# A change to a kernel

A Trainium2 kernel in Tile. Each change is traced through the code before it is run; then its result is given, and at the end why.

## The inputs

From the reference program:

~~~python
D_MODEL = 1024
BATCH = 1
SEQ = 1024
DEPTH = 2
GRID_W = 64
CTX_LEN = 256
HEAD_DIM = 64
MIX_HEADS = D_MODEL // HEAD_DIM
A_Q_HEADS = MIX_HEADS // 2
A_KV_HEADS = A_Q_HEADS // 4
B_Q_HEADS = MIX_HEADS - A_Q_HEADS
B_KV_HEADS = B_Q_HEADS // 4
WINDOW = 128
BLOCK = 128
NA_ROWS = 8
NA_COLS = 16
NA_QCOLS = 16
NA_KCOLS = NA_QCOLS + NA_COLS
C_HEADS = D_MODEL // (2 * HEAD_DIM)
C_V_DIM = 2 * HEAD_DIM
D_FF = 4 * D_MODEL
ROPE_THETA = 10000.0
EPS = 1e-6
A_QW = A_Q_HEADS * HEAD_DIM
A_KVW = A_KV_HEADS * HEAD_DIM
B_QW = B_Q_HEADS * HEAD_DIM
B_KVW = B_KV_HEADS * HEAD_DIM
EVEN_WIDTHS = (A_QW, A_KVW, A_KVW, B_QW, B_KVW, B_KVW)
EVEN_IN = A_QW + 2 * A_KVW + B_QW + 2 * B_KVW
EVEN_OUT = A_QW + B_QW
C_QKW = C_HEADS * 2 * HEAD_DIM
C_VW = C_HEADS * C_V_DIM
ODD_IN = 2 * C_QKW + C_VW
kernel_name = 'hybrid_dit_window_natten_diffattn'
_drawn_inputs = setup_inputs
def setup_inputs(seed: int = 0) -> dict:
    key = jax.random.key(seed)
    ks = jax.random.split(key, 22)
    n_even = (DEPTH + 1) // 2
    n_odd = DEPTH // 2
    def nrm(k, shape, s):
        return jax.random.normal(k, shape, jnp.float32) * s
    return {
        'x': nrm(ks[0], (BATCH, SEQ, D_MODEL), 1.0),
        'c': nrm(ks[1], (BATCH, D_MODEL), 1.0),
        'ctx': nrm(ks[2], (BATCH, CTX_LEN, D_MODEL), 1.0),
        'c_ctx': nrm(ks[3], (D_MODEL,), 1.0),
        'ada_w': nrm(ks[4], (DEPTH, D_MODEL, 6 * D_MODEL), 0.5 * D_MODEL ** -0.5),
        'ada_b': nrm(ks[5], (DEPTH, 6 * D_MODEL), 0.01),
        'norm1_g': 1.0 + nrm(ks[6], (DEPTH, D_MODEL), 0.05),
        'norm2_g': 1.0 + nrm(ks[7], (DEPTH, D_MODEL), 0.05),
        'even_w_in': nrm(ks[8], (n_even, D_MODEL, EVEN_IN), D_MODEL ** -0.5),
        'even_w_out': nrm(ks[9], (n_even, EVEN_OUT, D_MODEL), EVEN_OUT ** -0.5),
        'a_sink': nrm(ks[10], (n_even, A_Q_HEADS), 0.5),
        'b_rpb': nrm(ks[11], (n_even, B_Q_HEADS, 2 * NA_ROWS - 1, 2 * NA_COLS - 1), 0.1),
        'odd_w_in': nrm(ks[12], (n_odd, D_MODEL, ODD_IN), D_MODEL ** -0.5),
        'odd_w_out': nrm(ks[13], (n_odd, C_VW, D_MODEL), C_VW ** -0.5),
        'lam_q1': nrm(ks[14], (n_odd, HEAD_DIM), 0.1),
        'lam_k1': nrm(ks[15], (n_odd, HEAD_DIM), 0.1),
        'lam_q2': nrm(ks[16], (n_odd, HEAD_DIM), 0.1),
        'lam_k2': nrm(ks[17], (n_odd, HEAD_DIM), 0.1),
        'subln_g': 1.0 + nrm(ks[18], (n_odd, C_V_DIM), 0.05),
        'mlp_w1': nrm(ks[19], (DEPTH, D_MODEL, D_FF), D_MODEL ** -0.5),
        'mlp_w2': nrm(ks[20], (DEPTH, D_FF, D_MODEL), D_FF ** -0.5),
        'final_g': 1.0 + nrm(ks[21], (D_MODEL,), 0.05),
    }
def setup_inputs(seed=0):
    import zlib
    import numpy as np
    out = dict(_drawn_inputs(seed))
    spreads = {}
    factors = {'norm1_g': 6.887,
     'a_sink': 8.0,
     'b_rpb': 8.0,
     'lam_q1': 64.0,
     'lam_k1': 3.922,
     'lam_q2': 4.345,
     'subln_g': 7.004}
    for name, (base, spread) in spreads.items():
        noise = np.random.default_rng([zlib.crc32(name.encode()), seed]).standard_normal(out[name].shape)
        drawn = base * np.exp(spread * noise) if base else spread * noise
        out[name] = jnp.asarray(drawn.astype(out[name].dtype))
    for name, factor in factors.items():
        out[name] = (out[name] * factor).astype(out[name].dtype)
    return out
~~~

## The kernel

This version passes the check below. Parts that the changes do not touch are left out, as marked.

~~~python
import math
from contextlib import ExitStack
import numpy as np
import concourse.bass as bass
import concourse.tile as tile
from concourse import mybir
from concourse.masks import make_identity
from concourse._compat import with_exitstack
F32 = mybir.dt.float32
F32R = mybir.dt.float32r
AF = mybir.ActivationFunctionType
OP = mybir.AluOpType
AX = mybir.AxisListType
PSUM = bass.MemoryType.PSUM
DRAM = bass.MemoryType.DRAM
P = 128
D = 1024
NX = 1024
NC = 256
NT = NX + NC
KC = D // P
NFF = 32
EPS = 1e-6
BIG = 1e30
TILES = [(0, 512), (512, 512), (1024, 256)]
# ... lines 26 to 32 stand in the diff
SKEW2 = 1
COMB = 0
SHUF = [(i + 16) % 32 for i in range(32)]
def f32(ap):
    return ap.bitcast(F32)
class Pool:
    def __init__(self, tc, name, bufs=1, **kw):
        self.bufs = bufs if isinstance(bufs, dict) else {"": bufs}
        kw.setdefault("reuse_waits", "tile")
        if kw.get("space") == DRAM:
            del kw["reuse_waits"]
        self.cm = tc.tile_pool(name=name, bufs=1, **kw)
    def __enter__(self):
        self.pool = self.cm.__enter__()
        return self
    def __exit__(self, *a):
        return self.cm.__exit__(*a)
    def tile(self, shape, dtype, name, tag=None):
        tag = tag or name
        return self.pool.tile(shape, dtype, name=name, tag=tag, bufs=self.bufs.get(tag, self.bufs.get("", 1)))
@with_exitstack
def body(ctx: ExitStack, tc: tile.TileContext, ap):
    nc = tc.nc
    act, dve, pool, pe, sp = nc.scalar, nc.vector, nc.gpsimd, nc.tensor, nc.sync
    const = ctx.enter_context(Pool(tc, "const", 1))
# ... lines 58 to 67 stand in the diff
    ones = const.tile([P, P], F32, name="ones")
    pool.memset(ones, 1.0)
    mhalf = const.tile([P, 8], F32, name="mhalf")
    pool.memset(mhalf, -0.5)
    zero = const.tile([P, 1], F32, name="zero")
    pool.memset(zero, 0.0)
    def col_const(name, shape):
        t = const.tile(shape, F32, name=name)
        sp.dma_start(t, ap[name])
        return t
    cc = col_const("cc", [P, KC, 2])
    adab = col_const("ada_b", [P, 2, 48])
    n1g = col_const("norm1_g", [P, 2, KC])
    n2g = col_const("norm2_g", [P, 2, KC])
    subg = col_const("subln_g", [P, 1])
    sil = const.tile([P, KC, 32], F32, name="sil")
    pool.memset(sil, 0.0)
    se = small.tile([P, KC, 2], F32, name="se")
    act.activation(se, cc, AF.Exp, scale=-1.0)
    dve.tensor_scalar(se, se, 1.0, None, op0=OP.add)
    dve.reciprocal(se, se)
    dve.tensor_tensor(sil[:, :, 0:2], cc, se, op=OP.mult)
# ... lines 90 to 99 stand in the diff
                    "(k p) n -> p k n", p=P
                ),
            )
            for g in range(4):
                pe.matmul(
                    acc[32 * g : 32 * g + 32, :256],
                    lhsT=sil[:, half * 4 + g, :],
                    rhs=w[:, g, :],
                    start=(half == 0),
                    stop=(half == 1),
                    tile_position=(0, 32 * g),
                )
        sb = small.tile([P, 256], F32, name="adas")
        act.copy(sb, acc[:, :256])
        for b in range(2):
            pe.transpose(acc[:, 256 + b * P : 256 + b * P + P], sb[:, b * P : b * P + P], ident)
        red = small.tile([P, 2, 2], F32, name="adar")
        dve.tensor_reduce(
            red,
            acc[:, 256:512].rearrange("p (b g c) -> p b c g", b=2, g=4)[:, :, 0:2, :],
            axis=AX.X,
            op=OP.add,
        )
        dve.tensor_tensor(
            ada[layer][:, 2 * j : 2 * j + 2, :],
            red,
            adab[:, layer, 2 * j : 2 * j + 2].unsqueeze(2).to_broadcast([P, 2, 2]),
            op=OP.add,
        )
    def ada_gs(layer, gs, g, c0):
        dve.scalar_tensor_tensor(
            gs,
            ada[layer][:, c0 : c0 + KC, :],
            1.0,
            g[:, layer, :].unsqueeze(2).to_broadcast([P, KC, 2]),
            op0=OP.add,
            op1=OP.mult,
        )
    def wload(src, shape):
        st = wp.tile([P, 1024], F32, name="wst", tag="st")
        sp.dma_start(st, src)
        wh = wp.tile([P, 1024], F32R, name="wh", tag="wh")
        wl = wp.tile([P, 1024], F32R, name="wl", tag="wl")
        act.copy(wh, st)
        dve.tensor_tensor(wl, st, f32(wh), op=OP.subtract)
        return [w.rearrange("p (a b) -> p a b", b=shape) for w in (wh, wl)]
    def mm3(out, wh, wl, xh, xl, first, last):
        pe.matmul(out, lhsT=wh, rhs=xh, start=first, stop=False)
        pe.matmul(out, lhsT=wh, rhs=xl, start=False, stop=False)
        pe.matmul(out, lhsT=wl, rhs=xh, start=False, stop=last)
    def rstd_cols(ssq, nb):
        m = small.tile([P, 4], F32, name="ms")
        dve.tensor_scalar(m[:, :nb], ssq, 1.0 / D, EPS, op0=OP.mult, op1=OP.add)
# ... lines 153 to 155 left out
    def bcast(r, nb, psp, tag, sbp):
        dg = sbp.tile([P, 4, P], F32, name="dg", tag="tmp")
        for j in range(nb):
            dve.tensor_scalar(dg[:, j, :], ident, r[:, j : j + 1], None, op0=OP.mult)
        ps = psp.tile([P, 512], F32, name="rbp", tag=tag)
# ... lines 161 to 163 left out
        rb = sbp.tile([P, 512], F32, name="rb", tag="rb")
        act.copy(rb[:, : nb * P], ps[:, : nb * P])
        return rb
    def stats(h, w, psp, tag, sbp):
        nb = w // P
        acc = sbp.tile([P, 512], F32, name="sqa", tag="tmp")
        for k in range(KC):
            dst = acc if k == 0 else sbp.tile([P, 512], F32, name="sq", tag="tmp")
            act.activation(dst[:, :w], h[:, k, :w], AF.Square)
            if k:
                dve.tensor_tensor(acc[:, :w], acc[:, :w], dst[:, :w], op=OP.add)
        ps = psp.tile([P, 512], F32, name="sqt", tag=tag)
# ... lines 176 to 182 left out
    def modulate(t, h, rb, gs, layer, s0, y, sbp):
        w = TILES[t][1]
        c = 1 if t == 2 else 0
        yh, yl = y
        for k in range(KC):
            z = sbp.tile([P, 512], F32, name="z", tag="tmp")
            sh = ada[layer][:, s0 + k, c : c + 1]
            dve.scalar_tensor_tensor(
                z[:, :w], h[:, k, :w], gs[:, k, c : c + 1], rb[:, :w], op0=OP.mult, op1=OP.mult
            )
            act.activation(yh[:, k, :w], z[:, :w], AF.Identity, bias=sh)
            dve.scalar_tensor_tensor(
                yl[:, k, :w], z[:, :w], sh, f32(yh[:, k, :w]), op0=OP.add, op1=OP.subtract
            )
    def split(src, w, sbp):
        hi = sbp.tile([P, 512], F32R, name="hi", tag="tmp")
        lo = sbp.tile([P, 512], F32R, name="lo", tag="tmp")
        act.copy(hi[:, :w], src[:, :w])
        dve.tensor_tensor(lo[:, :w], src[:, :w], f32(hi[:, :w]), op=OP.subtract)
        return hi, lo
    def rope(ps, t, scale, tabs, sbp, grid=False):
        a, w = TILES[t]
        q = sbp.tile([P, 512], F32, name="q", tag="tmp")
# ... lines 206 to 216 left out
        cosT, sinT = tabs
        s = sbp.tile([P, 512], F32, name="s", tag="tmp")
        dve.stream_shuffle(s, q, mask=SHUF)
        pool.tensor_tensor(s, s, sinT[:, a : a + w], op=OP.mult)
        dve.tensor_tensor(q, q, cosT[:, a : a + w], op=OP.mult)
        r = sbp.tile([P, 512], F32, name="r", tag="tmp")
        dve.tensor_tensor(r, q, s, op=OP.add)
        return r
    def new_y(pl, t):
        w = TILES[t][1]
        return (
            pl.tile([P, KC, w], F32R, name=f"yh{t}"),
            pl.tile([P, KC, w], F32R, name=f"yl{t}"),
        )
    def proj(psp, W, y, w):
        ps = psp.tile([P, 512], F32, name="pj", tag="mm")
        for k in range(KC):
            mm3(ps[:, :w], W[0][:, k, :], W[1][:, k, :], y[0][:, k, :w], y[1][:, k, :w], k == 0, k == KC - 1)
        return ps
    def vproj(psp, Ws, y, b):
        ps = psp.tile([P, 512], F32, name="pv", tag="mm")
        sl = slice(b * P, b * P + P)
        for k in range(KC):
            wh, wl = (w[:, k % 4, :] for w in Ws[k // 4])
            yh, yl = y[0][:, k, sl], y[1][:, k, sl]
            pe.matmul(ps[:, :256], lhsT=yh, rhs=wh, start=(k == 0), stop=False)
# ... lines 243 to 251 stand in the diff
            for t in tiles:
                w = TILES[t][1]
                for i in range(GRP):
                    ps = proj(psp, W1[i], y[t], w)
                    r = sbp.tile([P, 512], F32, name="r", tag="tmp")
                    act.activation(r[:, :w], ps[:, :w], AF.Relu)
                    s = sbp.tile([P, 512], F32, name="s", tag="tmp")
                    dve.tensor_tensor(s[:, :w], r[:, :w], r[:, :w], op=OP.mult)
                    ah = sbp.tile([P, 512], F32R, name="ah")
                    al = sbp.tile([P, 512], F32R, name="al")
                    act.copy(ah[:, :w], s[:, :w])
                    dve.tensor_tensor(al[:, :w], s[:, :w], f32(ah[:, :w]), op=OP.subtract)
                    a[t, i] = (ah, al)
            for t in tiles:
                w = TILES[t][1]
                c = 1 if t == 2 else 0
                for blk in range(KC):
                    ps = psp.tile([P, 512], F32, name="m2", tag="mm")
                    for i in range(GRP):
                        ah, al = a[t, i]
                        mm3(
                            ps[:, :w],
                            W2[i][0][:, blk, :],
                            W2[i][1][:, blk, :],
                            ah[:, :w],
                            al[:, :w],
                            i == 0,
                            i == GRP - 1,
                        )
                    dve.scalar_tensor_tensor(
                        h[t][:, blk, :w],
                        ps[:, :w],
                        ada[layer][:, 40 + blk, c : c + 1],
                        h[t][:, blk, :w],
# ... lines 286 to 302 stand in the diff
        rb = bcast(r, w // P, psp, "mm", sbp)
        modulate(t, h, rb, gs, layer, s0, y, sbp)
    kst_pool = Pool(tc, "kst", 1)
# ... lines 306 to 322 stand in the diff
                act.activation(junk, xt, AF.Square, accum_out=ssq[:, j : j + 1])
                for half in range(2):
                    ps = ps0.tile([P, 512], F32, name="xtp", tag="aux")
# ... lines 326 to 373 stand in the diff
    with Pool(tc, "p1", {"": 1, "q": 6, "p": 8, "pT": 3, "bt": 5, "bm": 2, "nmask": 1}) as p1, Pool(tc, "ps1", {"sa": 2, "sc": 2, "pt": 2, "pv": 1, "mx": 1}, space=PSUM) as ps1:
        wmask = p1.tile([P, 384], F32, name="wmask")
        sp.dma_start(wmask, ap["wmask"])
        nsink = p1.tile([P, 8], F32, name="nsink")
        sp.dma_start(nsink, ap["a_sink"][:].unsqueeze(0).to_broadcast([P, 8]))
        dve.tensor_scalar(nsink, nsink, -1.0, None, op0=OP.mult)
        vna = p1.tile([P, 4, 4, P], F32, name="vna")
        for m in range(4):
            for rr in range(4):
                sp.dma_start(
# ... lines 384 to 397 stand in the diff
                out.append(two)
            return out
        def unit(g, q, qsel, band, nband, bias, vband, odst):
# ... lines 401 to 404 left out
            for i, hh in enumerate(HEAD_ORDER):
# ... lines 406 to 409 left out
                if band is not None:
                    S = ps1.tile([P, 512], F32, name="sa")
# ... lines 412 to 416 left out
                S = ps1.tile([P, 512], F32, name="sc")
                pe.matmul(S[:, :256], lhsT=qh, rhs=kst[g][:, NX:NT], start=True, stop=False)
                pe.matmul(S[:, :256], lhsT=ql, rhs=kst[g][:, NX:NT], start=False, stop=True)
# ... lines 420 to 447 left out
            pv = ps1.tile([P, 256], F32, name="pvp", tag="pv")
            vs = vband + [vt[:, 8 + j, g * 64 : g * 64 + 64] for j in range(2)]
            for ci, v in enumerate(vs):
                pt = ps1.tile([P, 512], F32, name="pt", tag="pt")
                for i in range(4):
                    pe.transpose(pt[:, i * P : i * P + P], prob[i][:, ci * P : ci * P + P], ident)
                pT = p1.tile([P, 512], F32, name="pT")
                act.copy(pT, pt)
                for s in range(2):
                    pe.matmul(
                        pv[64 * s : 64 * s + 64, :],
                        lhsT=v,
                        rhs=pT[:, 256 * s : 256 * s + 256],
# ... lines 461 to 464 left out
            for c in range(2):
                oh, ol, shp = odst(c)
                src = shp(pv[:, c * P : c * P + P])
                act.copy(oh, src)
                dve.tensor_tensor(ol, src, f32(oh), op=OP.subtract)
        fill = [(0, j) for j in range(8, 24)] + [(1, j) for j in range(24)]
        def filler():
            if fill:
                i, j = fill.pop(0)
                ada_piece(i, j, ps1, "mx")
# ... lines 475 to 489 stand in the diff
                    dve.scalar_tensor_tensor(
                        hc[:, :w],
                        ps[:, :w],
                        ada[0][:, 16 + blk, c : c + 1],
                        hc[:, :w],
# ... lines 495 to 504 stand in the diff
                    g,
                    q,
                    lambda x, j=j: x[:, j * P : j * P + P],
# ... lines 508 to 511 left out
                    lambda c, oh=oh, ol=ol, j=j: (
                        oh[:, c, j * P : j * P + P],
                        ol[:, c, j * P : j * P + P],
# ... lines 515 to 517 left out
                filler()
        out_proj0([2])
        for t in range(2):
# ... lines 521 to 527 stand in the diff
                    n = (b1 - b0) * P
                    qc = nb * P - a
                    oh, ol = oc[t, g]
                    unit(
# ... lines 532 to 537 left out
                        [vt[:, b, g * 64 : g * 64 + 64] for b in range(b0, b1)],
                        lambda c, oh=oh, ol=ol, qc=qc: (oh[:, c, qc : qc + P], ol[:, c, qc : qc + P], lambda x: x),
                    )
                    filler()
            nmask = p1.tile([P, 3, 384], F32, name="nmask")
# ... lines 543 to 549 stand in the diff
                    sp.dma_start(bt, ap["rpb"][4 * (g - 2) + hh, :, 4 - 4 * t : 16 - 4 * t, :])
                    rp.append(bt)
                for m in range(4):
                    k3 = kst[g][:, 0:NX].rearrange("p (r c) -> p r c", c=64)
                    c0 = NA_COL0[m]
                    sft = 16 + c0 - 16 * m
                    def bias(hh, m=m, rp=rp, sft=sft, nmask=nmask):
                        bm = p1.tile([P, 12, 32], F32, name="bm")
                        mm = nmask[:, (0 if m == 0 else 2 if m == 3 else 1), :]
                        pool.tensor_tensor(
                            bm,
                            mm.rearrange("p (r c) -> p r c", c=32),
# ... lines 562 to 565 left out
                    oh, ol = oc[t, g]
                    def odst(c, oh=oh, ol=ol, m=m):
                        v = lambda x: x[:, c, :].rearrange("p (i j) -> p i j", j=64)[:, :, 16 * m : 16 * m + 16]
                        return v(oh), v(ol), lambda x: x.rearrange("p (i j) -> p i j", j=16)
# ... lines 570 to 580 left out
            if t == 1:
                while fill:
                    filler()
# ... lines 584 to 596 stand in the diff
    hp.__enter__()
    yp.__enter__()
    psm = Pool(tc, "psm", 8, space=PSUM)
    psm.__enter__()
    h = {t: load_h(hp, t) for t in (2, 0, 1)}
    y = {t: new_y(yp, t) for t in (0, 2, 1)}
    pm = Pool(tc, "pm", MLP_BUFS)
    pm.__enter__()
    yn = {}
    def norm1(t):
        a, w = TILES[t]
# ... lines 608 to 617 stand in the diff
        sinT = p3.tile([P, NX], F32, name="sinT")
        sp.dma_start(cosT, ap["cosT"])
        sp.dma_start(sinT, ap["sinT"])
        for quart in range(4):
            Ws = [wload(ap["odd_v"][quart, i], 256) for i in range(2)]
            for b in range(10):
                t = 0 if b < 4 else (1 if b < 8 else 2)
# ... lines 625 to 631 stand in the diff
                for t in tiles:
                    a, w = TILES[t]
# ... lines 634 to 649 stand in the diff
        ld = p4.tile([P, 2], F32, name="ld")
        for i in range(2):
            dve.tensor_tensor(lv[:, 2 * i, :], lv[:, 2 * i, :], lv[:, 2 * i + 1, :], op=OP.mult)
            dve.tensor_reduce(ld[:, i : i + 1], lv[:, 2 * i, :], axis=AX.X, op=OP.add)
        act.activation(ld, ld, AF.Exp)
        nlam = p4.tile([P, 1], F32, name="nlam")
        dve.tensor_tensor(nlam, ld[:, 1:2], ld[:, 0:1], op=OP.subtract)
        dve.tensor_scalar(nlam, nlam, -LAM_INIT, None, op0=OP.add)
        gcol = p4.tile([P, 1], F32, name="gcol")
        dve.tensor_scalar(gcol, subg, 1.0 - LAM_INIT, None, op0=OP.mult)
        def out_proj_blk(t, blk):
# ... lines 661 to 673 stand in the diff
            pr = []
            for m in range(2):
                p = p4.tile([P, NT], F32, name="p")
                m3 = small.tile([P, 3], F32, name="m3")
                for ci, (c0, cw) in enumerate(((0, 512), (512, 512), (1024, 256))):
                    S = ps4.tile([P, 512], F32, name="s")
                    for n in range(2):
                        pe.matmul(
                            S[:, :cw],
                            lhsT=q[n][:, m, sl],
                            rhs=kt[:, m, c0 : c0 + cw],
# ... lines 685 to 699 left out
                act.activation(p, p, AF.Exp, bias=nm, scale=-1.0, accum_out=s2[:, m : m + 1])
                pr.append(p)
            return sl, s2, pr
        def stage_b(t, hd, v, sl, s2, pr):
            kap = small.tile([P, 1], F32, name="kap")
            dve.reciprocal(kap, s2[:, 1:2])
            dve.scalar_tensor_tensor(kap, kap, nlam, s2[:, 0:1], op0=OP.mult, op1=OP.mult)
            if COMB == 0:
                dve.scalar_tensor_tensor(pr[0], pr[1], kap, pr[0], op0=OP.mult, op1=OP.add)
            elif COMB == 1:
                act.activation(pr[1], pr[1], AF.Copy, scale=kap)
                pool.tensor_tensor(pr[0], pr[0], pr[1], op=OP.add)
            else:
                dve.tensor_scalar(pr[1], pr[1], kap, None, op0=OP.mult)
                pool.tensor_tensor(pr[0], pr[0], pr[1], op=OP.add)
            pv = ps4.tile([P, P], F32, name="pv", tag="pv")
            for c0, cn in ((0, 4), (4, 4), (8, 2)):
                pt = ps4.tile([P, 512], F32, name="pt", tag="pt")
                for j in range(cn):
                    c = c0 + j
                    pe.transpose(pt[:, j * P : j * P + P], pr[0][:, c * P : c * P + P], ident)
                pT = p4.tile([P, 512], F32, name="pT")
                act.copy(pT[:, : cn * P], pt[:, : cn * P])
                for j in range(cn):
                    c = c0 + j
                    pe.matmul(
                        pv, lhsT=pT[:, j * P : j * P + P], rhs=v[:, c, :], start=(c == 0), stop=(c == 9)
                    )
            return t, hd, sl, s2, pv
        def stage_c(t, hd, sl, s2, pv):
            sq = p4.tile([P, P], F32, name="sq")
            ss = small.tile([P, 1], F32, name="ss")
            act.activation(sq, pv, AF.Square, accum_out=ss)
            e = small.tile([P, 1], F32, name="e")
            dve.tensor_scalar(e, s2[:, 0:1], s2[:, 0:1], EPS, op0=OP.mult, op1=OP.mult)
# ... lines 735 to 737 left out
            o = p4.tile([P, P], F32, name="o")
            dve.tensor_scalar(o, pv, r, None, op0=OP.mult)
            ot = ps4.tile([P, 512], F32, name="ot", tag="pt")
            pe.transpose(ot[:, :P], o, ident)
            oh, ol = oc[t, hd]
            act.activation(oh[:, sl], ot[:, :P], AF.Copy, scale=gcol)
            dve.scalar_tensor_tensor(
                ol[:, sl], ot[:, :P], gcol, f32(oh[:, sl]), op0=OP.mult, op1=OP.subtract
# ... lines 746 to 754 left out
        for t in range(2):
            a = TILES[t][0]
            for hd in range(8):
                oc[t, hd] = tuple(op_.tile([P, 512], F32R, name=n) for n in ("oh", "ol"))
                kt = p4.tile([P, 2, NT], F32R, name="kt")
# ... lines 760 to 775 stand in the diff
                        out_proj_blk(0, hd)
            if t == 1:
                while pending or pend2:
                    push(None)
        for blk in range(KC):
            out_proj_blk(1, blk)
    o_cm.__exit__(None, None, None)
    hp = Pool(tc, "hp1", 1)
    yp = Pool(tc, "yp1", 1)
    psm = Pool(tc, "psm1", 8, space=PSUM)
    pm = Pool(tc, "pm1", MLP_BUFS)
    for x in (hp, yp, psm, pm):
        x.__enter__()
    h = {t: load_h(hp, t) for t in range(2)}
    y = {t: new_y(yp, t) for t in range(2)}
    p6 = Pool(tc, "p6", {"": 2, "fg": 1})
    p6.__enter__()
    fg = p6.tile([P, D], F32, name="fg")
    sp.dma_start(fg, ap["final_g"][:].unsqueeze(0).to_broadcast([P, D]))
    def final(t):
        for j in range(4):
            ss = small.tile([P, 2], F32, name="fss")
            pss = []
            for half in range(2):
                ps = psm.tile([P, 512], F32, name="ft", tag="mm")
                pss.append(ps)
                for k in range(4):
                    pe.transpose(ps[:, k * P : k * P + P], h[t][:, half * 4 + k, j * P : j * P + P], ident)
                sq = p6.tile([P, 512], F32, name="fsq")
                act.activation(sq, ps, AF.Square, accum_out=ss[:, half : half + 1])
            s1 = small.tile([P, 1], F32, name="fs1")
            dve.tensor_tensor(s1, ss[:, 0:1], ss[:, 1:2], op=OP.add)
            r = rstd_cols(s1, 1)
            o = p6.tile([P, D], F32, name="fo")
            for half in range(2):
                sl = slice(half * 512, half * 512 + 512)
# ... lines 812 to 819 stand in the diff
    t = np.arange(NX)
    row = (t // 64).astype(np.float32)
    col = (t % 64).astype(np.float32)
    inv = (np.float32(10000.0) ** (-np.arange(16, dtype=np.float32) / np.float32(16))).astype(np.float32)
# ... lines 824 to 829 left out
    cosT = np.ascontiguousarray(np.tile(cos.T, (2, 1)))
    sinT = np.ascontiguousarray(np.tile((sin * sign).T, (2, 1)))
# ... lines 832 to 835 left out
    for t in range(2):
        for ci, m in enumerate((0, 1, 3)):
# ... lines 838 to 845 left out
    return {"cosT": cosT, "sinT": sinT, "wmask": wmask, "nmask": nmask.reshape(P, 6, 384)}
def _blocks(w):
    k, n = w.shape
# ... lines 849 to 853 left out
def _columns(v, n):
    return np.ascontiguousarray(np.moveaxis(v.reshape(v.shape[:-1] + (n, P)), -1, 0))
def layout(i):
# ... lines 857 to 864 left out
    a = {
        "x": np.ascontiguousarray(np.asarray(i["x"])[0]),
        "ctx": np.ascontiguousarray(np.asarray(i["ctx"])[0]),
        "cc": np.ascontiguousarray(
            np.stack([np.asarray(i["c"])[0], np.asarray(i["c_ctx"])], axis=-1).reshape(KC, P, 2).transpose(1, 0, 2)
# ... lines 870 to 872 left out
        "norm1_g": _columns(np.asarray(i["norm1_g"]), KC),
# ... lines 874 to 908 left out
~~~

## The check

Each version is built for the chip and then run in the instruction-level simulator with its race detector on. The run must end, and the outputs must be finite and agree with the reference within bounds. A version can fail by a data race, a semaphore race, a deadlock, NaN or inf, wrong values, a read of memory that it has not written, or a refusal by the build. The simulator fills memory that was never written with NaN and refuses most reads of bytes that still belong to an earlier tile. Tile gives a tile its slot at its first write; tiles of one tag take their slots in the order in which the code first writes them, while other ready work may be reordered; a deadlock over slots is found when the kernel is built.

## Change 1, to the kernel above

~~~diff
--- before.py
+++ after.py
@@ -26,7 +26,7 @@
 LAM_INIT = 0.8 - 0.6 * math.exp(-0.3)
 HEAD_ORDER = (0, 2, 1, 3)
 NA_COL0 = (0, 8, 24, 32)
-XF = 4
+XG = 2
 MLP_BUFS = {"": 1, "tmp": 4, "ah": 6, "al": 6}
 GRP = 2
 SKEW = 1
@@ -58,10 +58,11 @@
     small = ctx.enter_context(Pool(tc, "small", {"": 5, "adas": 2, "adar": 2}))
     wp = ctx.enter_context(Pool(tc, "w", {"st": 3, "wh": 4, "wl": 4}, side="right"))
     dram = ctx.enter_context(Pool(tc, "dram", 1, space=DRAM))
-    hD = dram.tile([P, KC, NT], F32, name="hD")
-    qD = dram.tile([2, D, NT], F32, name="qD")
-    kD = dram.tile([2, D, NT], F32, name="kD")
-    vD = dram.tile([NT, D], F32, name="vD")
+    hD = [dram.tile([P, KC, w], F32, name=f"hD{t}") for t, (_, w) in enumerate(TILES)]
+    qD0 = [[dram.tile([2, 256, w], F32, name=f"qD{t}{g}") for g in range(4)] for t, (_, w) in enumerate(TILES)]
+    qD1 = [[dram.tile([2, P, w], F32, name=f"rD{t}{i}") for i in range(KC)] for t, (_, w) in enumerate(TILES[:2])]
+    kD = [dram.tile([2, P, NT], F32, name=f"kD{i}") for i in range(KC)]
+    vD = [dram.tile([NT, 256], F32, name=f"vD{i}") for i in range(4)]
     nvD = dram.tile([NX, P], F32, name="nvD")
     ident = const.tile([P, P], F32, name="ident")
     make_identity(nc, ident)
@@ -90,10 +91,10 @@
     ada = [const.tile([P, 48, 2], F32, name=f"ada{i}") for i in range(2)]
     gs1 = [const.tile([P, KC, 2], F32, name=f"gs1_{i}") for i in range(2)]
     gs2 = [const.tile([P, KC, 2], F32, name=f"gs2_{i}") for i in range(2)]
-    def ada_piece(layer, j, psp, tag):
+    def ada_piece(layer, j, psp, tag, wsrc=None):
         acc = psp.tile([P, 512], F32, name="acc", tag=tag)
         for half in range(2):
-            w = wp.tile([P, 4, 256], F32, name="adaw", tag="st")
+            w = (wsrc or wp).tile([P, 4, 256], F32, name="adaw", tag="st")
             sp.dma_start(
                 w,
                 ap["ada_w"][layer, half * 512 : half * 512 + 512, j * 256 : j * 256 + 256].rearrange(
@@ -243,9 +244,9 @@
             pe.matmul(ps[:, :256], lhsT=yh, rhs=wl, start=False, stop=False)
             pe.matmul(ps[:, :256], lhsT=yl, rhs=wh, start=False, stop=(k == KC - 1))
         return ps
-    def mlp(layer, fs, tiles, h, y, psp, sbp):
-        for f0 in range(fs[0], fs[1], GRP):
-            grp = range(f0, f0 + GRP)
+    def mlp(layer, g, tiles, h, y, psp, sbp):
+        if True:
+            grp = range(g * GRP, g * GRP + GRP)
             W1 = [wload(ap["mlp_w1"][layer, f], P) for f in grp]
             W2 = [wload(ap["mlp_w2"][layer, f * P : f * P + P, :], P) for f in grp]
             a = {}
@@ -286,17 +287,28 @@
                         op0=OP.mult,
                         op1=OP.add,
                     )
-    def mlp_phase(layer, first, rest, h, y, psp, sbp, after_first):
+    def mlp_phase(layer, first, rest, h, y, psp, sbp, after):
+        ng = NFF // GRP
+        run = lambda g, tiles: mlp(layer, g, tiles, h, y, psp, sbp)
+        norm = lambda t: norm_mod(layer, t, h[t], gs2[layer], 24, y[t], psp, sbp)
         for t in first:
-            norm_mod(layer, t, h[t], gs2[layer], 24, y[t], psp, sbp)
-        mlp(layer, (0, XF), first, h, y, psp, sbp)
+            norm(t)
+        run(0, first)
         for t in rest:
-            norm_mod(layer, t, h[t], gs2[layer], 24, y[t], psp, sbp)
-        mlp(layer, (0, XF), rest, h, y, psp, sbp)
-        mlp(layer, (XF, NFF - XF), list(first) + list(rest), h, y, psp, sbp)
-        mlp(layer, (NFF - XF, NFF), [0], h, y, psp, sbp)
-        after_first()
-        mlp(layer, (NFF - XF, NFF), [t for t in list(first) + list(rest) if t], h, y, psp, sbp)
+            norm(t)
+        for g in range(1, XG):
+            run(g, first)
+        for g in range(XG):
+            run(g, rest)
+        for g in range(XG, ng - XG):
+            run(g, first + rest)
+        order = sorted(first + rest)
+        for i, t in enumerate(order):
+            for g in range(ng - XG, ng):
+                run(g, [t])
+                if i and g == ng - XG:
+                    after(order[i - 1])
+        after(order[-1])
     def norm_mod(layer, t, h, gs, s0, y, psp, sbp):
         w = TILES[t][1]
         r = stats(h, w, psp, "mm", sbp)
@@ -306,17 +318,19 @@
     kst_p = kst_pool.__enter__()
     kst = [kst_p.tile([P, NT], F32R, name=f"kst{g}") for g in range(4)]
     vt = kst_p.tile([P, 10, 256], F32, name="vt")
-    with Pool(tc, "p0", {"": 1, "tmp": 6}) as p0, Pool(tc, "ps0", {"mm": 6, "aux": 2}, space=PSUM) as ps0:
-        cosT = p0.tile([P, NX], F32, name="cosT")
-        sinT = p0.tile([P, NX], F32, name="sinT")
-        y = [new_y(p0, t) for t in range(3)]
-        hs = []
-        for t, (a, w) in enumerate(TILES):
+    with ExitStack() as es:
+        ps0 = es.enter_context(Pool(tc, "ps0", {"mm": 6, "aux": 2}, space=PSUM))
+        p0 = es.enter_context(Pool(tc, "p0", {"": 1, "tmp": 6}))
+        pa = Pool(tc, "pa", {"": 12})
+        pa.__enter__()
+        y = [None] * 3
+        def load_x(t, stp):
+            a, w = TILES[t]
             nb = w // P
             h = p0.tile([P, KC, 512], F32, name="h", tag="h")
             ssq = small.tile([P, 4], F32, name="ssq")
             for j in range(nb):
-                xt = wp.tile([P, 1024], F32, name="xt", tag="st")
+                xt = stp.tile([P, 1024], F32, name="xt", tag="st")
                 src = ap["ctx"][j * P : j * P + P, :] if t == 2 else ap["x"][a + j * P : a + j * P + P, :]
                 sp.dma_start(xt, src)
                 junk = p0.tile([P, 1024], mybir.dt.bfloat16, name="junk")
@@ -326,48 +340,60 @@
                     for k in range(4):
                         kk = half * 4 + k
                         pe.transpose(ps[:, k * P : k * P + P], xt[:, kk * P : kk * P + P], ident)
-                    dve.tensor_copy(
+                    act.copy(
                         h[:, half * 4 : half * 4 + 4, j * P : j * P + P], ps.rearrange("p (k n) -> p k n", k=4)
                     )
-            sp.dma_start(hD[:, :, a : a + w], h[:, :, :w])
+            sp.dma_start(hD[t], h[:, :, :w])
             r = rstd_cols(ssq[:, :nb], nb)
             rb = bcast(r, nb, ps0, "aux", p0)
-            if t == 0:
-                for j in range(8):
-                    ada_piece(0, j, ps0, "mm")
-                ada_gs(0, gs1[0], n1g, 8)
-                sp.dma_start(cosT, ap["cosT"])
-                sp.dma_start(sinT, ap["sinT"])
+            return h, rb
+        h, rb = load_x(0, pa)
+        y[0] = new_y(p0, 0)
+        cosT = p0.tile([P, NX], F32, name="cosT")
+        sinT = p0.tile([P, NX], F32, name="sinT")
+        for j in range(8):
+            ada_piece(0, j, ps0, "mm", pa)
+        ada_gs(0, gs1[0], n1g, 8)
+        Wk = wload(ap["even_qk"][4], P)
+        modulate(0, h, rb, gs1[0], 0, 0, y[0], p0)
+        sp.dma_start(cosT, ap["cosT"])
+        sp.dma_start(sinT, ap["sinT"])
+        pa.__exit__(None, None, None)
+        p0b = es.enter_context(Pool(tc, "p0b", 1))
+        for t in (2, 1):
+            y[t] = new_y(p0b, t)
+        for t in (1, 2):
+            h, rb = load_x(t, wp)
             modulate(t, h, rb, gs1[0], 0, 0, y[t], p0)
         def store_k(g0, hi, lo, a, w):
             for j in range(2):
                 sp.dma_start(f32(kst[g0 + j])[0:64, a : a + w], f32(hi)[64 * j : 64 * j + 64, :w])
                 sp.dma_start(f32(kst[g0 + j])[64:128, a : a + w], f32(lo)[64 * j : 64 * j + 64, :w])
-        def qk_block(blk, is_k, head0, roped):
-            W = wload(ap["even_qk"][blk], P)
-            for t, (a, w) in enumerate(TILES):
+        def qk_block(blk, is_k, head0, roped, tiles, W=None):
+            W = W or wload(ap["even_qk"][blk], P)
+            for t in tiles:
+                a, w = TILES[t]
                 ps = proj(ps0, W, y[t], w)
                 r = rope(ps, t, 1.0 if is_k else -0.125, (cosT, sinT) if roped else None, p0, not (is_k or roped))
                 hi, lo = split(r, w, p0)
                 if is_k:
                     store_k(head0, hi, lo, a, w)
                 else:
-                    sp.dma_start(qD[0, head0 * 64 : head0 * 64 + P, a : a + w], f32(hi)[:, :w])
-                    sp.dma_start(qD[1, head0 * 64 : head0 * 64 + P, a : a + w], f32(lo)[:, :w])
-        if True:
-            qk_block(4, True, 0, True)
-            qk_block(9, True, 2, False)
-            Ws = [wload(ap["even_v"][i], 256) for i in range(2)]
-            for b in range(10):
-                t = 0 if b < 4 else (1 if b < 8 else 2)
-                ps = vproj(ps0, Ws, y[t], b - TILES[t][0] // P)
-                act.copy(vt[:, b, :], ps[:, :256])
-                if b < 8:
-                    sp.dma_start(nvD[b * P : b * P + P, :], vt[:, b, P : 2 * P])
-            for i in range(4):
-                qk_block(i, False, 2 * i, True)
-            for i in range(4):
-                qk_block(5 + i, False, 8 + 2 * i, False)
+                    r0 = head0 % 4 * 64
+                    for n, x in enumerate((hi, lo)):
+                        sp.dma_start(qD0[t][head0 // 4][n, r0 : r0 + P, :], f32(x)[:, :w])
+        qk_block(4, True, 0, True, range(3), Wk)
+        qk_block(9, True, 2, False, range(3))
+        Ws = [wload(ap["even_v"][i], 256) for i in range(2)]
+        for b in range(10):
+            t = 0 if b < 4 else (1 if b < 8 else 2)
+            ps = vproj(ps0, Ws, y[t], b - TILES[t][0] // P)
+            act.copy(vt[:, b, :], ps[:, :256])
+            if b < 8:
+                sp.dma_start(nvD[b * P : b * P + P, :], vt[:, b, P : 2 * P])
+        for tiles in ((2, 0), (1,)):
+            for i in range(8):
+                qk_block(i if i < 4 else i + 1, False, 2 * i, i < 4, tiles)
     oc = {}
     o_cm = Pool(tc, "o0", {"oh": 5, "ol": 5, "hc": 2}, side="right")
     op_ = o_cm.__enter__()
@@ -384,14 +410,14 @@
                     vna[rr * 32 : rr * 32 + 32, m, :, :],
                     nvD.rearrange("(rg rr c) d -> rr c rg d", rg=4, rr=4)[rr, NA_COL0[m] : NA_COL0[m] + 32, :, :],
                 )
-        def load_q(g, a, w):
+        def load_q(g, tt):
+            w = TILES[tt][1]
             out = []
             for pr in range(2):
                 two = []
                 for n in range(2):
                     t = p1.tile([P, 2, 512], F32R, name="q", tag="q")
-                    r0 = (4 * g + 2 * pr) * 64
-                    src = qD[n, r0 : r0 + P, a : a + w].rearrange("(h d) n -> d h n", d=64)
+                    src = qD0[tt][g][n, pr * P : pr * P + P, :].rearrange("(h d) n -> d h n", d=64)
                     sp.dma_start(f32(t)[0:64, :, :w], src)
                     sp.dma_start(f32(t)[64:128, :, :w], src)
                     two.append(t)
@@ -475,15 +501,15 @@
         def new_o(t, g):
             oc[t, g] = tuple(op_.tile([P, 2, TILES[t][1]], F32R, name=n) for n in ("oh", "ol"))
             return oc[t, g]
-        def out_proj0(tiles):
+        def out_proj0(tiles, tags=("mx",)):
             for blk in range(KC):
                 W = wload(ap["even_w_out"][blk], P)
                 for t in tiles:
                     a, w = TILES[t]
                     c = 1 if t == 2 else 0
                     hc = op_.tile([P, 512], F32, name="hc")
-                    sp.dma_start(hc[:, :w], hD[:, blk, a : a + w])
-                    ps = ps1.tile([P, 512], F32, name="op", tag="mx")
+                    sp.dma_start(hc[:, :w], hD[t][:, blk, :])
+                    ps = ps1.tile([P, 512], F32, name="op", tag=tags[blk % len(tags)])
                     for k in range(KC):
                         oh, ol = (x[:, k % 2, :] for x in oc[t, k // 2])
                         mm3(ps[:, :w], W[0][:, k, :], W[1][:, k, :], oh, ol, k == 0, k == KC - 1)
@@ -495,10 +521,10 @@
                         op0=OP.mult,
                         op1=OP.add,
                     )
-                    sp.dma_start(hD[:, blk, a : a + w], hc[:, :w])
+                    sp.dma_start(hD[t][:, blk, :], hc[:, :w])
         for g in range(4):
             new_o(2, g)
-            q = load_q(g, NX, NC)
+            q = load_q(g, 2)
             for j in range(2):
                 oh, ol = oc[2, g]
                 unit(
@@ -521,7 +547,7 @@
             a = TILES[t][0]
             for g in range(2):
                 new_o(t, g)
-                q = load_q(g, a, 512)
+                q = load_q(g, t)
                 for nb in range(4 * t, 4 * t + 4):
                     b0, b1 = max(0, nb - 1), min(8, nb + 2)
                     off = (b0 - (nb - 1)) * P
@@ -543,7 +569,7 @@
             sp.dma_start(nmask, ap["nmask"][:, 3 * t : 3 * t + 3, :])
             for g in range(2, 4):
                 new_o(t, g)
-                q = load_q(g, a, 512)
+                q = load_q(g, t)
                 rp = []
                 for hh in range(4):
                     bt = p1.tile([P, 12, 48], F32, name="bt")
@@ -584,13 +610,13 @@
                 ada_gs(0, gs2[0], n2g, 32)
                 ada_gs(1, gs1[1], n1g, 8)
                 ada_gs(1, gs2[1], n2g, 32)
-            out_proj0([t])
+            out_proj0([t], ("mx", "sa", "sc") if t == 1 else ("mx",))
     kst_pool.__exit__(None, None, None)
     o_cm.__exit__(None, None, None)
     def load_h(pl, t):
         a, w = TILES[t]
         x = pl.tile([P, KC, w], F32, name=f"h{t}")
-        sp.dma_start(x, hD[:, :, a : a + w])
+        sp.dma_start(x, hD[t])
         return x
     hp = Pool(tc, "hp", 1)
     yp = Pool(tc, "yp", 1)
@@ -608,10 +634,8 @@
         yn[t] = new_y(yp, t)
         norm_mod(1, t, h[t], gs1[1], 0, yn[t], psm, pm)
         if t < 2:
-            sp.dma_start(hD[:, :, a : a + w], h[t])
-    mlp_phase(0, [0, 2], [1], h, y, psm, pm, lambda: norm1(0))
-    norm1(1)
-    norm1(2)
+            sp.dma_start(hD[t], h[t])
+    mlp_phase(0, [0, 2], [1], h, y, psm, pm, norm1)
     pm.__exit__(None, None, None)
     with Pool(tc, "p3", {"": 1, "tmp": 8}) as p3:
         cosT = p3.tile([P, NX], F32, name="cosT")
@@ -625,7 +649,7 @@
                 ps = vproj(psm, Ws, yn[t], b - TILES[t][0] // P)
                 v = p3.tile([P, 512], F32, name="v", tag="tmp")
                 act.copy(v[:, :256], ps[:, :256])
-                sp.dma_start(vD[b * P : b * P + P, quart * 256 : quart * 256 + 256], v[:, :256])
+                sp.dma_start(vD[quart][b * P : b * P + P, :], v[:, :256])
         for is_k, tiles in ((True, (0, 1, 2)), (False, (0,)), (False, (1,))):
             for i in range(KC):
                 W = wload(ap["odd_qk"][i + (8 if is_k else 0)], P)
@@ -634,16 +658,15 @@
                     ps = proj(psm, W, yn[t], w)
                     r = rope(ps, t, 1.0 if is_k else -0.125, (cosT, sinT), p3)
                     hi, lo = split(r, w, p3)
-                    dst = kD if is_k else qD
-                    sp.dma_start(dst[0, i * P : i * P + P, a : a + w], f32(hi)[:, :w])
-                    sp.dma_start(dst[1, i * P : i * P + P, a : a + w], f32(lo)[:, :w])
+                    for n, x in enumerate((hi, lo)):
+                        sp.dma_start(kD[i][n, :, a : a + w] if is_k else qD1[t][i][n], f32(x)[:, :w])
     psm.__exit__(None, None, None)
     yp.__exit__(None, None, None)
     hp.__exit__(None, None, None)
     o_cm = Pool(tc, "o1", {"oh": 12, "ol": 12, "hc": 2}, side="right")
     op_ = o_cm.__enter__()
     oc = {}
-    with Pool(tc, "p4", {"": 1, "kt": 2, "v": 2, "qt": 4, "p": 8, "pT": 4, "sq": 2, "o": 2}) as p4, Pool(tc, "ps4", {"s": 3, "pt": 2, "pv": 2, "mx": 1}, space=PSUM) as ps4:
+    with Pool(tc, "p4", {"": 1, "kt": 2, "v": 2, "qt": 4, "p": 8, "pT": 4, "sq": 2, "o": 2}) as p4, Pool(tc, "ps4", {"s": 4, "pt": 2, "pv": 2}, space=PSUM) as ps4:
         lv = p4.tile([P, 4, 64], F32, name="lv")
         for i, n in enumerate(("lam_q1", "lam_k1", "lam_q2", "lam_k2")):
             sp.dma_start(lv[:, i, :], ap[n][:].unsqueeze(0).to_broadcast([P, 64]))
@@ -661,13 +684,13 @@
             W = wload(ap["odd_w_out"][blk], P)
             a = TILES[t][0]
             hc = op_.tile([P, 512], F32, name="hc")
-            sp.dma_start(hc, hD[:, blk, a : a + 512])
-            ps = ps4.tile([P, 512], F32, name="op", tag="mx")
+            sp.dma_start(hc, hD[t][:, blk, :])
+            ps = ps4.tile([P, 512], F32, name="op", tag="s")
             for k in range(KC):
                 oh, ol = oc[t, k]
                 mm3(ps, W[0][:, k, :], W[1][:, k, :], oh, ol, k == 0, k == KC - 1)
             dve.scalar_tensor_tensor(hc, ps, ada[1][:, 16 + blk, 0:1], hc, op0=OP.mult, op1=OP.add)
-            sp.dma_start(hD[:, blk, a : a + 512], hc)
+            sp.dma_start(hD[t][:, blk, :], hc)
         def stage_a(kt, q, b):
             sl = slice(b * P, b * P + P)
             s2 = small.tile([P, 2], F32, name="s2")
@@ -760,16 +783,16 @@
                 q = []
                 for n in range(2):
                     qt = p4.tile([P, 2, 512], F32R, name="qt")
-                    src = qD[n, hd * P : hd * P + P, a : a + 512].rearrange("(m d) n -> d m n", d=64)
+                    src = qD1[t][hd][n].rearrange("(m d) n -> d m n", d=64)
                     sp.dma_start(f32(qt)[0:64, :, :], src)
                     sp.dma_start(f32(qt)[64:128, :, :], src)
                     q.append(qt)
                     sp.dma_start(
                         f32(kt)[64 * n : 64 * n + 64, :, :],
-                        kD[n, hd * P : hd * P + P, :].rearrange("(m d) n -> d m n", d=64),
+                        kD[hd][n].rearrange("(m d) n -> d m n", d=64),
                     )
                 v = p4.tile([P, 10, P], F32, name="v")
-                sp.dma_start(v, vD[:, hd * P : hd * P + P].rearrange("(b p) d -> p b d", p=P))
+                sp.dma_start(v, vD[hd // 2][:, hd % 2 * P : hd % 2 * P + P].rearrange("(b p) d -> p b d", p=P))
                 for b in range(4):
                     push((t, hd, v, *stage_a(kt, q, b)))
                     if t == 1 and b == 3:
@@ -812,8 +835,7 @@
                 dve.scalar_tensor_tensor(o[:, sl], pss[half], r[:, 0:1], fg[:, sl], op0=OP.mult, op1=OP.mult)
             row = TILES[t][0] + j * P
             sp.dma_start(ap["out"][row : row + P, :], o)
-    mlp_phase(1, [0], [1], h, y, psm, pm, lambda: final(0))
-    final(1)
+    mlp_phase(1, [0], [1], h, y, psm, pm, final)
     for x in (p6, pm, psm, yp, hp):
         x.__exit__(None, None, None)
 def _constants():
~~~

### Trace

**Step 1. The hunks in order.**
- `XF = 4` becomes `XG = 2`, counted in groups of `GRP = 2`.
- `hD`, `qD`, `kD`, `vD` split into DRAM tiles `hD[t]`, `qD0[t][g]`, `qD1[t][i]`, `kD[i]`, `vD[i]`.
- `ada_piece` takes a staging pool `wsrc`.
- `mlp` runs one group `g`.
- `mlp_phase` has a new order and the callback `after(t)`.
- Phase 0: pools `ps0`, `p0`, `pa` (12 slots), later `p0b`; `load_x(t, stp)`.
- The PSUM copy in `load_x` moves to `act`; `Wk` is loaded early; `y[1]`, `y[2]` move to `p0b`; q blocks run in two passes into `qD0`.
- `load_q(g, tt)` reads `qD0`.
- `out_proj0` takes `tags` and uses `hD[t]`.
- Three `load_q` callers pass a tile index.
- `out_proj0([1])` rotates over "mx", "sa", "sc"; `load_h` reads `hD[t]`.
- `norm1` becomes the callback.
- Writes to `vD[quart]`, `kD[i]`, `qD1[t][i]`.
- `ps4`: "s" 4, "mx" removed.
- `out_proj_blk` uses tag "s".
- Reads of `qD1`, `kD`, `vD`.
- `final` becomes the callback.

**Step 2. `mlp_phase`.** `ng = 16`. Layer 0, `first=[0,2]`, `rest=[1]`: tiles 0 and 2 get g=0, 1, then 2..13; tile 1 gets g=0, 1, then 2..13. `order=[0,1,2]`. Tile 0 runs g=14, 15. Tile 1 runs 14, `after(0)`, 15. Tile 2 runs 14, `after(1)`, 15, then `after(2)`. Does any `after(t)` precede the last update of `h[t]`? is called past g=15 of `t`. Layer 1 gives `final(0)` after `run(14,[1])` and `final(1)` last. Each tile gets 16 groups, f = 0..31, and `norm(t)` precedes its first run.

**Step 3. Slots in the MLP.** `yn[t] = new_y(yp, t)` reuses the single slot of `yh{t}`/`yl{t}`. The last reader of `y[t]` is `run(15,[t])`, already written before `after(t)`. One `run` holds four "wh" and four "wl" tiles against 4 slots, all read inside that call. "ah" peaks at 3 tiles × 2 = 6 against 6. `final` holds two "mm" tiles of 8. No slot waits on a later instruction.

**Step 4. SBUF while `pa` is open.** Per partition, in KiB: `wp` 11 × 4 = 44; `kst` 4 × 5 + `vt` 10 = 30; `pa` 12 × 4 = 48 (`xt` and `adaw` are both 4096 bytes, tag "st"). `p0`: `h` 16, `junk` 2, "tmp" 6 × 2 = 12, `rb` 2, `yh0`+`yl0` 32, tables 8, total 72. Sum 194. `const` prints about 3.5 (`ident` 512 B, `ones` 512, `sil` 1024, `adab` 384, `ada` 768, the rest near 500); `small` about 5 ("adas" 2048 B plus narrow columns). About 203 KiB against the roughly 208 usable that the Trainium skill, "SBUF — State Buffer", gives. Some `small` tiles sit in omitted lines, so the margin of about 5 KiB is approximate.

After `pa.__exit__`, `p0b` holds `y[1]` 32 + `y[2]` 16 = 48, the same size. The old `p0` held 72 + 48 = 120; the peak is unchanged. `pa` is opened last and closed before `p0b` opens, so the pool order is nested.

**Step 5. Reuse of `pa` bytes.** `pa` takes 4 `xt` and 16 `adaw` tiles through 12 slots; the 13th needs one of the first 12 released, and the readers of the first `xt` (Square, transposes) come earlier. Can `modulate(1, ...)` write `y[1]` over bytes of a live `adaw`? The writes use `gs1[0]` and `ada[0][:, s0+k]`. `ada_gs(0, gs1[0], n1g, 8)` reads columns 8..15 (pieces 4..7), and the shifts come from pieces 0..3, so each write follows pieces 4..7. For the other pieces the order rests on the pool release, whose builder lines are not printed. `gs1[0]` itself is written before all three `modulate` calls.

**Step 6. `Wk` held early.** It occupies one of 4 "wh" and "wl" slots until `qk_block(4, ..., Wk)`. No `wload` lies between. Its "st" tile is freed by the copy and subtract, so the `xt` tiles of `load_x(1, wp)` rotate through 3 slots. `W or wload(...)` sees a non-empty list. `h` (one slot) for t=1 waits for `modulate(0)` and the `hD[0]` store, both earlier in the code. The table DMAs precede the first `rope`.

**Step 7. The `act.copy` from PSUM.** ScalarE reads PSUM fp32 and writes SBUF, which the Trainium skill, "PSUM — Partial Sum Buffer", allows. `ps` is its own tile, written by four transposes and read only by this copy. Its ScalarE neighbours, the Square of `xt` and the copy in `bcast`, touch other tiles.

**Step 8. `qD0` indices.** i=0: blk 0, head0 0, g 0, r0 0. i=1: head0 2, g 0, r0 128. i=3: blk 3, head0 6, g 1, r0 128. i=4: blk 5, head0 8, g 2, r0 0, unroped. i=7: blk 8, head0 14, g 3, r0 128. `head0 % 4 * 64` groups as `(head0 % 4) * 64`. The old row `(4g+2pr)*64` equals row `pr*128` within group g. Passes (2,0) and (1,) fill all 12 tiles in both `n` before any `load_q`; callers pass 2 for the context and `t` otherwise.

**Step 9. Layer 1 DRAM.** `kD[i]` columns 0..1279 are written over three tiles; `qD1[0..1][0..7]` by the two q passes; both are read with the matching index. `vD`: hd=3 reads `vD[1][:, 128:256]`, old columns 384..511; hd=7 reads `vD[3][:, 128:256]`, columns 896..1023. All ten row blocks are written. `hD[t]` is written whole in `load_x` before `out_proj0` reads it; `norm1` rewrites t<2 before `out_proj_blk`. Reads and writes name the same tile, so Tile records the dependency.

**Step 10. PSUM tags.** `ps1` stays at 2+2+2+1+1 = 8 banks; "op" under "sa" or "sc" is `[P, 512]` fp32, one bank. It runs after the last `unit` and after `fill` is empty; each tile opens with `first=True` and is read at once by the DVE. `ps4` is 4+2+2 = 8. Could "op" under "s" wait on a score tile that is freed later? `stage_a` returns `sl, s2, pr`, so no `S` outlives it. "op" needs `oc[0, k]`, pushed during t=0 and drained, at the latest, by pushes of t=1 hd=0; the body of `push` is left out, and the call site is unchanged. A later `S` waiting for "op" waits on code written before it, which forms no cycle.

**Step 11. Weighing.** No index, coverage or slot fault follows from the printed lines. The open points are the SBUF peak near 200 KiB and the handover from `pa` to `p0b`. The riskiest new access is the write of `y[1]` into bytes freed by `pa.__exit__(None, None, None)`, which stands before `p0b` is opened. The forecast is a pass, with a refusal for space as the next most likely outcome.

Verdict before the run: it passes the check (chance of passing: 80 in 100).

### Result

The version deadlocked.

~~~text
DeadlockException: Deadlock detected!
Tile v_23133 (needed by I-23134, InstDMACopy from kernel.py::795) is waiting for a slot of tag 'v' (without tag= or offset=, a tile's tag is its name) of pool 'p4' (bufs=2); all of that tag's slots are held by v_22373, v_22753.
Tile oh_22362 (needed by I-22622, InstActivation from kernel.py::766) is waiting for a slot of tag 'oh' (without tag= or offset=, a tile's tag is its name) of pool 'o1' (bufs=12); all of that tag's slots are held by oh_18144, oh_18427, oh_18772, oh_19117, oh_19462, oh_19807, oh_20152, oh_20497, oh_20842, oh_21222, oh_21602, oh_21982.
Tile pt_22795 (needed by I-22796, InstMatmult from kernel.py::743) is waiting for a slot of tag 'pt' (without tag= or offset=, a tile's tag is its name) of pool 'ps4' (bufs=2); all of that tag's slots are held by ot_22620, ot_22703.
Tile wh_24016 (needed by I-24018, InstTensorCopy from kernel.py::144) is waiting for a slot of tag 'wh' (without tag= or offset=, a tile's tag is its name) of pool 'w' (bufs=4); all of that tag's slots are held by wh_23469, wh_23849, wh_23946, wh_23981.
Tile e_23373 (needed by I-23374, InstTensorScalarPtr from kernel.py::757) is waiting for a slot of tag 'e' (without tag= or offset=, a tile's tag is its name) of pool 'small' (bufs=5); all of that tag's slots are held by e_22910, e_22993, e_23076, e_23207, e_23290.
Tile hc_23950 (needed by I-23951, InstDMACopy from kernel.py::687) is waiting for a slot of tag 'hc' (without tag= or offset=, a tile's tag is its name) of pool 'o1' (bufs=2); all of that tag's slots are held by hc_23473, hc_23853.
Tile wst_24119 (needed by I-24120, InstDMACopy from kernel.py::141) is waiting for a slot of tag 'st' of pool 'w' (bufs=3); all of that tag's slots are held by wst_24014, wst_24049, wst_24084.
[cut]
~~~

## Trying a fix

The `oh` line shows 12 slots full: eight `oh` tiles of t=0 and those of t=1 heads 0 to 3. `oh_22362`, head 4, needs one from t=0. Every `out_proj_blk(0, blk)` reads all `oc[0, k]`, so none is free before `out_proj_blk(0, 7)`, called only at hd=7. Formerly its PSUM tile had tag "mx" and could run ahead of the heads. Now `tag="s"` queues it behind their score tiles. Meanwhile `ot_22620` and `ot_22703` hold both "pt" slots, so `stage_b`, then `stage_a` stop; the message is cut, but "p" likely closes the circle. Step 10 missed this wait. All eight projections must precede head 4's `stage_c`. Moving their calls keeps the four "s" slots; 16 `oh`/`ol` slots would cost 16 KiB.

~~~diff
--- before.py
+++ after.py
@@ -796,6 +796,7 @@
                 for b in range(4):
                     push((t, hd, v, *stage_a(kt, q, b)))
-                    if t == 1 and b == 3:
-                        out_proj_blk(0, hd)
+                    if t == 1 and b == 3 and hd < 4:
+                        out_proj_blk(0, 2 * hd)
+                        out_proj_blk(0, 2 * hd + 1)
             if t == 1:
                 while pending or pend2:
~~~

Heads 0 to 3 issue blocks 0 to 7, each once, so the readers of `oc[0, k]` all stand before the thirteenth `oh` and `ol` writes, and "s" order no longer opposes them. The first call stays at b=3 of head 0, where the pending stages of t=0 were already drained. No pool grows; two adjacent blocks fit "hc" 2 and "wh" 4. The remaining risk is a fault in a later phase or in the `pa` handover that the deadlock hid. Chance of passing: 85 in 100.

The patched version passed the check.

The run confirms that calling all eight t=0 projections by head 3 removes the deadlock, which is found at the build; the patched version then passed in the simulator and was not run on a chip. The 12 slots had asked the same of the passing kernel: there too all eight projections had to run before head 4's first `oh` write. That t=0 was "already drained" guesses at the left-out body of `push`.

## Why change 1 failed

The rule that decides the case comes from the check's description: tiles of one tag are first written in code order, while other ready work may be reordered. With 12 slots for 16 `oc[t, hd]` tiles, the kernel could not run in plain code order even before the change. What protected it was `tag="mx"`, which let the t=0 projections be scheduled ahead of their place in the code. The shared tag "s" took that freedom away.

On a chip. The build stops while the instructions are being ordered, so no program exists and nothing reaches a chip.

The trace in hindsight. Step 10 asked the right question, whether "op" can wait on an `S`, and closed it wrongly with "so no `S` outlives it". That is true of each `S`, but `stage_a` itself can stall with an `S` not yet written or not yet freed, and "op" must wait its turn behind it. The step's "waits on code written before it, which forms no cycle" is sound only if no earlier work waits on later code, and head 4's `oh` write waits on `out_proj_blk(0, 7)`, which the code calls later. It never asked whether the passing kernel could run in code order, and so whether a new order on tag "s" was harmless. It never counted the "oh" slots.

The printed code allowed that count: `Pool(tc, "o1", {"oh": 12, "ol": 12, "hc": 2}` stands against 2 × 8 = 16 allocations, and `oh, ol = oc[t, k]` shows which of them stay live. The patched version makes plain code order sufficient for these slots.

Step 11's "No index, coverage or slot fault follows from the printed lines" is therefore false. The bank sums of step 10 hold, but a sum of banks says nothing of the order within a tag.

To carry over. When a tile moves from its own tag into a tag shared with other work, list what its readers and writers release, and count those tags' slots against the tiles live in code order. If more tiles are live than there are slots, the old code relied on running that work early, and the shared tag's write order can forbid it.
